# A change to a kernel

A Trainium2 kernel in Tile. Each change is traced through the code before it is run; then its result is given, and at the end why.

## The inputs

From the reference program:

~~~python
D_MODEL = 1024
BATCH = 1
SEQ = 1024
DEPTH = 2
BLOCK = 128
N_META = 16
PAD = BLOCK - N_META
EPS = 1e-6
HEAD_DIM = 64
SWA_HEADS = 8
SWA_KV_HEADS = 2
SWA_GROUP = SWA_HEADS // SWA_KV_HEADS
WINDOW = 128
SB_HEADS = 4
SB_SUB = 64
GLA_HEADS = 4
GLA_DK = 32
GLA_DV = 64
GLA_GATE_RANK = 16
GLA_TAU = 16.0
GLA_CHUNK = 16
SWA_WIDTH = SWA_HEADS * HEAD_DIM
SB_WIDTH = SB_HEADS * HEAD_DIM
GLA_WIDTH = GLA_HEADS * GLA_DV
MIX_WIDTH = SWA_WIDTH + SB_WIDTH + GLA_WIDTH
SWA_KV_WIDTH = SWA_KV_HEADS * HEAD_DIM
GLA_K_WIDTH = GLA_HEADS * GLA_DK
IN_COLS = (SWA_WIDTH + 2 * SWA_KV_WIDTH) + 3 * SB_WIDTH + (2 * GLA_K_WIDTH + GLA_WIDTH + GLA_GATE_RANK + GLA_WIDTH)
PEER_HEADS = 8
N_KEYS = 64
N_EXPERTS = N_KEYS * N_KEYS
PEER_DK = 256
PEER_HALF = PEER_DK // 2
PEER_TOPK = 16
kernel_name = "hymba_swa_stickbreak_gla_peer"
_drawn_inputs = setup_inputs
def setup_inputs(seed: int = 0) -> dict:
    key = jax.random.key(seed)
    ks = jax.random.split(key, 18)
    nrm = jax.random.normal
    f32 = jnp.float32
    return {
        "x": nrm(ks[0], (BATCH, SEQ, D_MODEL), f32),
        "meta_tokens": nrm(ks[1], (N_META, D_MODEL), f32),
        "attn_norm": 1.0 + 0.02 * nrm(ks[2], (DEPTH, D_MODEL), f32),
        "w_in": nrm(ks[3], (DEPTH, D_MODEL, IN_COLS), f32) * D_MODEL ** -0.5,
        "attn_sinks": 0.5 * nrm(ks[4], (DEPTH, SWA_HEADS), f32),
        "gla_gate_w2": nrm(ks[5], (DEPTH, GLA_GATE_RANK, GLA_K_WIDTH), f32) * GLA_GATE_RANK ** -0.5,
        "gla_gate_b": 0.1 * nrm(ks[6], (DEPTH, GLA_K_WIDTH), f32),
        "swa_out_norm": 1.0 + 0.02 * nrm(ks[7], (DEPTH, SWA_WIDTH), f32),
        "sb_out_norm": 1.0 + 0.02 * nrm(ks[8], (DEPTH, SB_WIDTH), f32),
        "gla_out_norm": 1.0 + 0.02 * nrm(ks[9], (DEPTH, GLA_WIDTH), f32),
        "w_out": nrm(ks[10], (DEPTH, MIX_WIDTH, D_MODEL), f32) * MIX_WIDTH ** -0.5,
        "ffn_norm": 1.0 + 0.02 * nrm(ks[11], (DEPTH, D_MODEL), f32),
        "peer_w_q": nrm(ks[12], (DEPTH, D_MODEL, PEER_HEADS * PEER_DK), f32) * D_MODEL ** -0.5,
        "peer_sub_keys": nrm(ks[13], (DEPTH, PEER_HEADS, 2, N_KEYS, PEER_HALF), f32) * PEER_HALF ** -0.5,
        "peer_u": nrm(ks[14], (DEPTH, N_EXPERTS, D_MODEL), f32) * D_MODEL ** -0.5,
        "peer_v": nrm(ks[15], (DEPTH, N_EXPERTS, D_MODEL), f32) * PEER_TOPK ** -0.5,
        "final_norm": 1.0 + 0.02 * nrm(ks[16], (D_MODEL,), f32),
    }
def setup_inputs(seed=0):
    import zlib
    import numpy as np
    out = dict(_drawn_inputs(seed))
    spreads = {}
    factors = {'attn_sinks': 64.0,
     'gla_gate_b': 2.862,
     'swa_out_norm': 9.594,
     'sb_out_norm': 11.098,
     'gla_out_norm': 18.236,
     'ffn_norm': 10.199,
     'final_norm': 23.303}
    for name, (base, spread) in spreads.items():
        noise = np.random.default_rng([zlib.crc32(name.encode()), seed]).standard_normal(out[name].shape)
        drawn = base * np.exp(spread * noise) if base else spread * noise
        out[name] = __import__('jax').numpy.asarray(drawn.astype(out[name].dtype))
    for name, factor in factors.items():
        out[name] = (out[name] * factor).astype(out[name].dtype)
    return out
~~~

## The kernel

This version passes the check below. Parts that the changes do not touch are left out, as marked.

~~~python
import contextlib
import itertools
import numpy as np
import concourse.bacc as _bacc
import concourse.bass as bass
import concourse.tile as tile
from concourse import mybir
from concourse._compat import with_exitstack
from concourse.bass_utils import run_bass_kernel_spmd as _run
from concourse.masks import make_identity
F32 = mybir.dt.float32
F32R = mybir.dt.float32r
F16 = mybir.dt.float16
BF16 = mybir.dt.bfloat16
U32 = mybir.dt.uint32
AF = mybir.ActivationFunctionType
ALU = mybir.AluOpType
AX = mybir.AxisListType
DEPTH = 2
BUD = 0.3
LAG = 1
EVERY = 24
HQ = 5
GLAG = 2
PR = 17
PEND = 29
QE = 31
WIDE = True
D = 1024
KT = 8
META = 16
T = 1024 + META
NEG = -1.0e30
EPS = 1e-6
GSC = float(2 ** 15)
STARTS = [0, 16, 24, 32, 40, 44, 48, 52] + list(range(56, 64))
# ... lines 37 to 39 left out
        self.meta = c0 < META
# ... lines 41 to 52 left out
def tile_trunk(ctx, tc, h0, w_pk, wgate, w2, glab, w_out, wqT, keysT, u_pk, v_w, sinks,
               n_attn, n_ffn, n_mix, n_fin, out):
    nc = tc.nc
    ACT, DVE, POOL, PE, SP = nc.scalar, nc.vector, nc.gpsimd, nc.tensor, nc.sync
    const = ctx.enter_context(tc.tile_pool(name="const", bufs=1))
    dram = ctx.enter_context(tc.tile_pool(name="scr", bufs=1, space=bass.MemoryType.DRAM))
    psum = ctx.enter_context(tc.tile_pool(name="ps", bufs=1, space=bass.MemoryType.PSUM))
    G_EL, HW = 32 * 528, KT * 272
    SPAN = [("qaT", 1088), ("qbT", 544), ("qcT", 272), ("kcT", 272), ("cum", 272), ("gr", 544), ("vc", 768), ("gl", 272)]
    place = {}
    NG = 10
    def lay(ar, plan, o, lim=None):
        for t, e, b in plan:
            e = (e + 7) // 8 * 8
            at = place.setdefault(t, [ar, [], 0])[1]
            while len(at) < b and (lim is None or o + e <= lim):
                at.append(o)
                o += e
        return o
    r0 = lay(0, [("whi", 1024, 2), ("wlo", 1024, 2), ("ah", 272, 4), ("al", 272, 4)], 0)
    HA, HB, HC = r0, r0 + HW, r0 - HW
    MIX = (r0 + 2 * HW, r0 + 3 * HW)
# ... lines 75 to 104 left out
    arenas = [const.tile([128, end_r], F32R, name="arena_r"), const.tile([128, max(end_p, end_a)], F32, name="arena")]
    wide = [("sel", 2), ("pc", 1), ("pp", 1), ("pmt", 1), ("osq", 1)]
    def widen():
        o = place["qaT0"][1][0]
        for t, n in wide:
            for i in range(n):
                place[t][1].append(o)
                o += 512
        assert o <= place["gl0"][1][0]
    def narrow():
        for t, n in wide:
            del place[t][1][-n:]
    def sb(shape, dt, tag, bufs=1):
        pl = place[tag]
        off = pl[1][pl[2] % len(pl[1])]
        pl[2] += 1
        n = 1
        for x in shape[1:]:
            n *= x
        words = (n * (2 if dt in (F16, BF16) else 4) + 3) // 4
        assert (dt == F32R) == (pl[0] == 0), tag
        a = arenas[pl[0]][0:shape[0], off:off + words]
        if dt not in (F32, F32R):
            a = a.bitcast(dt)
        a = a[:, 0:n]
        if len(shape) == 3:
            a = a.rearrange("p (a b) -> p a b", b=shape[2])
        elif len(shape) == 4:
            a = a.rearrange("p (a b c) -> p a b c", b=shape[2], c=shape[3])
        elif len(shape) == 5:
            a = a.rearrange("p (a b c d) -> p a b c d", b=shape[2], c=shape[3], d=shape[4])
        return a
    banks = [psum.tile([128, 512], F32, tag=f"b{i}", name=f"b{i}", bufs=1) for i in range(8)]
    rings = {}
    def set_rings(**kw):
        for tag, bs in kw.items():
            rings[tag] = [bs, 0]
    def ps1(tag="a"):
        r = rings[tag]
        r[1] += 1
        return banks[r[0][(r[1] - 1) % len(r[0])]]
    set_rings(d=(0, 1), o=(2,), a=(3, 4, 5, 6, 7), h=(0, 1, 6, 7), g=(2, 3), v=(4, 5, 6, 7, 2, 3))
    ident = const.tile([128, 128], F32, name="ident")
    make_identity(nc, ident)
    ident16 = const.tile([128, 128], F16, name="ident16")
    DVE.tensor_copy(ident16, ident)
    identb = const.tile([128, 128], BF16, name="identb")
    DVE.tensor_copy(identb, ident)
    ones = const.tile([128, 128], F32, name="ones")
    DVE.memset(ones, 1.0)
    zb = const.tile([128, 128], BF16, name="zb")
    DVE.memset(zb, 0.0)
    zf = const.tile([128, 1], F32, name="zf")
    DVE.memset(zf, 0.0)
    mc = const.tile([128, 128], F32, name="mc")
    POOL.affine_select(out=mc, in_=ones, pattern=[[1, 128]], compare_op=ALU.is_ge, fill=0.0, base=0,
                       channel_multiplier=-1)
    mp = const.tile([128, 128], F32, name="mp")
# ... lines 163 to 166 left out
    tri = const.tile([128, 128], U32, name="tri")
    DVE.tensor_copy(tri, trif)
    gm = const.tile([128, 16, 8], F32, name="gm")
# ... lines 170 to 174 left out
    blk2 = const.tile([128, 2], F32, name="blk2")
# ... lines 176 to 178 left out
    ind32 = const.tile([128, 32], F32, name="ind32")
# ... lines 180 to 185 left out
    rstA = const.tile([128, 272], F32, name="rstA")
    DVE.memset(rstA, 1.0)
    DVE.memset(rstA[:, 16:272].rearrange("p (b t) -> p b t", t=128)[:, :, 0:1], 0.0)
    mhalf = const.tile([128, 16], F32, name="mhalf")
    DVE.memset(mhalf, -0.5)
    g_attn = const.tile([128, DEPTH, KT], F32, name="g_attn")
    g_ffn = const.tile([128, DEPTH, KT], F32, name="g_ffn")
    g_mix = const.tile([128, DEPTH, KT], F32, name="g_mix")
    g_fin = const.tile([128, KT], F32, name="g_fin")
    sink_b = const.tile([128, DEPTH, 8], F32, name="sink_b")
    glab_sb = const.tile([128, DEPTH], F32, name="glab_sb")
    w2s = const.tile([32, DEPTH, 128], F32, name="w2s")
    def load_constants():
        SP.dma_start(w2s[0:16], w2.rearrange("l r c -> r l c"))
        SP.dma_start(w2s[16:32], w2.rearrange("l r c -> r l c"))
        SP.dma_start(glab_sb, glab)
        SP.dma_start(g_mix, n_mix)
        SP.dma_start(sink_b, sinks.rearrange("l h -> (l h)").unsqueeze(0).to_broadcast([128, 16]).rearrange(
            "p (l h) -> p l h", l=DEPTH))
        SP.dma_start(g_ffn, n_ffn)
        SP.dma_start(g_fin, n_fin)
    hv = [None] + [[dram.tile([128, T], F32, name=f"h{v}_{k}", tag=f"h{v}_{k}") for k in range(KT)]
# ... lines 208 to 210 left out
    def hload(ver, k, sp):
        ht = sb([128, 528], F32, "ht", 4)
        SP.dma_start(ht[:, 0:sp.w], hv[ver][k][:, sp.c0:sp.c1])
        return ht
    def hsq(ver, k, sp, ht):
        acc = sqs[ver][:, sp.c0:sp.c1]
        if k == 0:
            ACT.activation(acc, ht[:, 0:sp.w], AF.Square)
        else:
            sq = sb([128, 528], F32, "nsq", 2)
            ACT.activation(sq[:, 0:sp.w], ht[:, 0:sp.w], AF.Square)
            POOL.tensor_tensor(acc, acc, sq[:, 0:sp.w], op=ALU.add)
    def hupdate(ver, k, sp, ht, ps):
        w = sp.w
        DVE.tensor_tensor(ht[:, 0:w], ht[:, 0:w], ps, op=ALU.add)
        SP.dma_start(hv[ver][k][:, sp.c0:sp.c1], ht[:, 0:w])
        hsq(ver, k, sp, ht)
    QSPL = (POOL,)
    lo_eng = {"seq": [POOL], "i": 0}
    def split_on(*engines):
        lo_eng["seq"] = engines
    def split(src, hi, lo):
        ACT.activation(hi, src, AF.Copy)
        eng = lo_eng["seq"][lo_eng["i"] % len(lo_eng["seq"])]
        lo_eng["i"] += 1
        n = src.shape[1]
        parts = [(eng, 0, n)] if not isinstance(eng, tuple) else [(e, i * n // 2, (i + 1) * n // 2)
                                                                  for i, e in enumerate(eng)]
        for e, a, b in parts:
            e.tensor_tensor(lo[:, a:b], src[:, a:b], hi[:, a:b].bitcast(F32), op=ALU.subtract)
    def wload(src, n=1024):
        raw = sb([128, n], F32, "wraw", 4)
        SP.dma_start(raw, src)
        return raw
    def wtile(src, n=1024):
        raw = wload(src, n)
        n = raw.shape[1]
        hi = sb([128, n], F32R, "whi", 3)
        lo = sb([128, n], F32R, "wlo", 3)
        split(raw, hi, lo)
        return hi, lo
    class Rows:
        def __init__(self, halves):
            self.halves = halves
        def at(self, lo, k, o, w):
            c = self.halves[k // 4] + lo * (HW // 2) + k % 4 * 272 + o
            return arenas[0][:, c:c + w]
        def several(self, lo, k0, nk):
            c = self.halves[k0 // 4] + lo * (HW // 2) + k0 % 4 * 272
            return arenas[0][:, c:c + nk * 272].rearrange("p (k t) -> p k t", t=272)
    def dense(wsrc, x, sp, xo=0):
        wh, wl = wtile(wsrc)
        ps = ps1("d")[:, 0:sp.w]
        for k in range(KT):
            ks = slice(k * 128, (k + 1) * 128)
            for i, (wt, low) in enumerate(((wh, 0), (wh, 1), (wl, 0))):
                PE.matmul(ps, wt[:, ks], x.at(low, k, xo, sp.w), start=(k == 0 and i == 0),
                          stop=(k == KT - 1 and i == 2))
        return ps
    def rstd(ver, sp, sqk=None):
# ... lines 271 to 285 left out
        for a, b, m in grp:
            DVE.tensor_scalar(ms[0:m, a:b], ss[0:m, a:b], 1.0 / D, EPS, op0=ALU.mult, op1=ALU.add)
            POOL.tensor_tensor(rs[0:m, a:b], ms[0:m, a:b], mhalf[0:m, a:b], op=ALU.pow)
        ps = ps1("d")
# ... lines 290 to 296 left out
    def apply(ver, sp, g, x, rb, ks=range(KT), src=None):
        w = sp.w
        for k in ks:
            xt = sb([128, 528], F32, "ht")
            if src is None:
                SP.dma_start(xt[:, 0:w], hv[ver][k][:, sp.c0:sp.c1])
            DVE.scalar_tensor_tensor(xt[:, 0:w], xt[:, 0:w] if src is None else src[:, k], g[:, k:k + 1], rb[:, 0:w],
                                     op0=ALU.mult, op1=ALU.mult)
            xh = x.at(0, k, 0, w)
            ACT.activation(xh, xt[:, 0:w], AF.Copy)
            DVE.tensor_tensor(x.at(1, k, 0, w), xt[:, 0:w], xh.bitcast(F32), op=ALU.subtract)
    m_scr = [[dram.tile([128, KT * 128], F32, name=f"m{l}_{i}", tag=f"m{l}_{i}") for i in range(8)]
             for l in range(DEPTH)]
    def make_m(l, lo, hi):
        for i in range(lo, hi):
            wq = [wload(wqT[l, 2 * i + e]) for e in range(2)]
            kt = sb([128, 2, 64], F32, "kt", 2)
            SP.dma_start(kt, keysT[l][:, 2 * i:2 * i + 2, :])
            for half in range(2):
                ps = ps1("d")
# ... lines 317 to 325 left out
                ACT.activation(mk, tp, AF.Copy)
                SP.dma_start(m_scr[l][i][:, half * 512:half * 512 + 512], mk)
    class Layer:
        pass
    def slot(n):
        return (n + 2) % 6
    def attn_layer(l):
        L = Layer()
        L.kaT = sb([128, 768], F32, "kaT")
        L.kbT = sb([128, 2, T], F32, "kbT")
        L.va = sb([128, 6, 128], F32, "va")
        L.vb = sb([128, 9, 256], F32, "vb")
        L.S = sb([128, 256], F32, "S")
        L.last = l == DEPTH - 1
        return L
    def evac(dst, pss, sp, **kw):
        ACT.activation(dst[:, 0:sp.w], pss, AF.Copy, scale=kw.get("scale", 1.0))
    def proj_span(l, L, sp, x):
        A = Layer()
        w = sp.w
        A.sp = sp
        A.mo = mo = META if sp.meta else 0
        A.b0 = b0 = (sp.c0 + mo - META) // 128
        def proj(g):
            return dense(w_pk[l, g], x, sp)
# ... lines 351 to 372 left out
        A.qaT = sb([128, 4, 272], F32, "qaT" + pr)
        A.qbT = sb([128, 2, 272], F32, "qbT" + pr)
        A.qcT = sb([128, 272], F32, "qcT" + pr)
        A.kcT = sb([128, 272], F32, "kcT" + pr)
        A.cum = cum = sb([128, 272], F32, "cum" + pr)
        A.gr = sb([128, 2, 272], F32, "gr" + pr)
        A.vc = sb([128, 3, 256], F32, "vc" + pr)
        for i in range(2):
            evac(L.kbT[:, i, sp.c0:sp.c1], proj(i), sp)
        for i in range(2):
            evac(A.qbT[:, i], proj(2 + i), sp, scale=0.125)
        for i in range(2):
            vtrans(4 + i, L.vb, 128 * i, b0 + 1, False)
        yield A
        if sp.meta:
            POOL.memset(L.kaT[:, slot(-1) * 128:slot(-1) * 128 + 112], 0.0)
        evac(L.kaT[:, slot(b0) * 128 - mo:slot(b0) * 128 - mo + w], proj(6), sp)
        vtrans(7, L.va, 0, slot(b0), True)
        for i in range(4):
            evac(A.qaT[:, i], proj(8 + i), sp, scale=0.125)
        evac(A.kcT, proj(12), sp)
        evac(A.qcT, proj(13), sp, scale=32.0 ** -0.5)
        graw = sb([128, KT, 16], F32, "graw")
        SP.dma_start(graw, wgate[l])
        ghl = sb([128, KT, 32], F32R, "ghl")
        ACT.activation(ghl[:, :, 0:16], graw, AF.Copy)
# ... lines 399 to 403 left out
        A.gl = sb([32, 272], F32, "gl" + pr)
# ... lines 405 to 407 left out
        for i in range(2):
            pss = proj(16 + i)
            evac(A.gr[:, i], pss, sp)
        yield A
    def gla_gate(l, A):
        w = A.sp.w
        ps = ps1()
        PE.matmul(ps[:, 0:w], w2s[:, l, :], A.gl[:, 0:w], start=True, stop=True)
        A.la = la = sb([128, 272], F32, "la")
        A.lb = lb = sb([128, 272], F32, "lb")
        ACT.activation(la[:, 0:w], ps[:, 0:w], AF.Abs, bias=glab_sb[:, l:l + 1])
        ACT.activation(la[:, 0:w], la[:, 0:w], AF.Tanh, scale=0.5)
        DVE.tensor_scalar(lb[:, 0:w], ps[:, 0:w], glab_sb[:, l:l + 1], 0.0, op0=ALU.add, op1=ALU.min)
    def gla_setup(l, L, A):
        sp, mo, w, cum = A.sp, A.mo, A.sp.w, A.cum
        lb, la = A.lb, A.la
        DVE.tensor_tensor(lb[:, 0:w], lb[:, 0:w], la[:, 0:w], op=ALU.add)
        DVE.tensor_tensor_scan(cum[:, 0:w], rstA[:, 16 - mo:16 - mo + w], lb[:, 0:w], 0.0, op0=ALU.mult, op1=ALU.add)
        c4 = cum[:, mo:mo + 256]
        q4 = A.qcT[:, mo:mo + 256]
        k4 = A.kcT[:, mo:mo + 256]
        A.fac = fac = sb([128, 8, 128], F32, "fac")
        A.fl8 = sb([128, 2, 256], F32, "fl8")
        POOL.memset(A.fl8, 0.0)
        def lev(a, Lw):
            return a.rearrange("p (g a l) -> p g a l", a=2, l=Lw)
        def facv(i, Lw):
            return fac[:, i, :].rearrange("p (g l) -> p g l", l=Lw)
        for li, Lw in enumerate((64, 32, 16, 8)):
            cv = lev(c4, Lw)
            ref = cv[:, :, 0, Lw - 1:Lw].to_broadcast([128, 128 // Lw, Lw])
            DVE.tensor_tensor(facv(2 * li, Lw), ref, cv[:, :, 0, :], op=ALU.subtract)
            DVE.tensor_tensor(facv(2 * li + 1, Lw), cv[:, :, 1, :], ref, op=ALU.subtract)
        ACT.activation(fac, fac, AF.Exp, scale=1.0 / 16.0)
        for li, Lw in enumerate((64, 32, 16)):
            DVE.tensor_tensor(facv(2 * li, Lw), facv(2 * li, Lw), lev(k4, Lw)[:, :, 0, :], op=ALU.mult)
            DVE.tensor_tensor(facv(2 * li + 1, Lw), facv(2 * li + 1, Lw), lev(q4, Lw)[:, :, 1, :], op=ALU.mult)
        DVE.tensor_tensor(facv(7, 8), facv(7, 8), lev(q4, 8)[:, :, 1, :], op=ALU.mult)
        for e in range(2):
            DVE.tensor_tensor(lev(A.fl8[:, e], 8)[:, e::2, 0, :], facv(6, 8)[:, e::2], lev(k4, 8)[:, e::2, 0, :],
                              op=ALU.mult)
        A.qin = qin = sb([128, 256], F32, "qin", 2)
        ACT.activation(qin, c4, AF.Exp, scale=1.0 / 16.0)
        DVE.tensor_tensor(qin, qin, q4, op=ALU.mult)
        A.kin = kin = sb([128, 272], F32, "kin", 2)
        cb = c4.rearrange("p (b t) -> p b t", t=128)
        DVE.tensor_tensor(kin[:, mo:mo + 256].rearrange("p (b t) -> p b t", t=128),
                          cb[:, :, 127:128].to_broadcast([128, 2, 128]), cb, op=ALU.subtract)
        if sp.meta:
            DVE.tensor_tensor(kin[:, 0:16], cum[:, 15:16].to_broadcast([128, 16]), cum[:, 0:16], op=ALU.subtract)
        ACT.activation(kin[:, 0:w], kin[:, 0:w], AF.Exp, scale=1.0 / 16.0)
        DVE.tensor_tensor(kin[:, 0:w], kin[:, 0:w], A.kcT[:, 0:w], op=ALU.mult)
        A.dt = sb([128, 2], F32, "dt", 2)
        ACT.activation(A.dt.unsqueeze(2), cb[:, :, 127:128], AF.Exp, scale=1.0 / 16.0)
        if sp.meta and not L.last:
            A.vmeta = sb([16, 128], F32, "vmeta")
            SP.dma_start(A.vmeta, L.va[112:128, slot(-1), :])
        A.mix = Rows(MIX)
    def tq_of(A, n):
        return 0 if n < 0 else A.mo + (n - A.b0) * 128
    def post(l, A, src, k0, nk, b0, nb, m, t0, gate=False, scale=1.0, eps=None):
        w = nb * nk * m
        sq = sb([128, 512], F32, "osq")
        mt = sb([128, 512], F32, "pmt")
        ACT.activation(mt[:, 0:w], src, AF.Copy, scale=scale)
        ACT.activation(sq[:, 0:w], src, AF.Square, scale=scale)
        n = nb * nk
        ss = ps1()
        for j in range(n):
            PE.matmul(ss[0:m, 2 * j:2 * j + 2], sq[:, j * m:(j + 1) * m], blk2, start=True, stop=True)
        ms = sb([128, 8], F32, "oms")[0:m, 0:2 * n]
        if eps is None:
            DVE.tensor_scalar(ms, ss[0:m, 0:2 * n], 1.0 / 64, EPS, op0=ALU.mult, op1=ALU.add)
        else:
            DVE.scalar_tensor_tensor(ms, ss[0:m, 0:2 * n], 1.0 / 64, eps, op0=ALU.mult, op1=ALU.add)
        POOL.tensor_tensor(ms, ms, mhalf[0:m, 0:2 * n], op=ALU.pow)
        rs = ps1()
        for j in range(n):
            for e in range(2):
                PE.matmul(rs[64 * e:64 * e + 64, j * m:(j + 1) * m],
                          ms[:, 2 * j + e:2 * j + e + 1].to_broadcast([m, 64]), ident[0:m, 0:m], start=True, stop=True)
        def v4(a):
            return a[:, 0:w].rearrange("p (b k q) -> p b k q", k=nk, q=m)
        if gate:
            DVE.tensor_tensor(mt[:, 0:w], mt[:, 0:w], rs[:, 0:w], op=ALU.mult)
            DVE.tensor_tensor(v4(mt)[:, 0], v4(mt)[:, 0], A.gr[:, :, t0:t0 + m], op=ALU.mult)
        else:
            for k in range(nk):
                DVE.scalar_tensor_tensor(v4(mt)[:, :, k], v4(mt)[:, :, k], g_mix[:, l, k0 + k:k0 + k + 1],
                                         v4(rs)[:, :, k], op0=ALU.mult, op1=ALU.mult)
        def dst(lo):
            return A.mix.several(lo, k0, nk)[:, :, t0:t0 + nb * m].rearrange("p k (b q) -> p b k q", q=m)
        ACT.activation(dst(0), v4(mt), AF.Copy)
        A.done = DVE.tensor_tensor(dst(1), v4(mt), dst(0).bitcast(F32), op=ALU.subtract).ins
    def swa(l, L, A, n):
        meta = n < 0
        m = META if meta else 128
        tq = tq_of(A, n)
        prev, cur = slot(n - 1), slot(n)
        ks = [(0, slot(-1) * 128 + 112, 16)] if meta else [(0, prev * 128, 256)] if cur == prev + 1 else [
            (0, prev * 128, 128), (128, cur * 128, 128)]
        svs = []
        eps = sb([128, 8], F32, "eps")[0:m]
        for kh in range(2):
# ... lines 512 to 544 left out
            ACT.activation(es_, es_, AF.Exp)
            DVE.tensor_tensor(den, den, es_, op=ALU.add)
            DVE.scalar_tensor_tensor(eps[:, 4 * kh:4 * kh + 4], den, EPS, den, op0=ALU.mult, op1=ALU.mult)
            svs.append(sv)
            yield
        oT = None
        for kh, sv in enumerate(svs):
# ... lines 552 to 554 left out
            tv = tp.rearrange("p (i q) -> p i q", i=4)
            if oT is None:
                oT = ps1()
            ov = oT[:, 0:4 * m].rearrange("p (k q) -> p k q", k=4)[:, 2 * kh:2 * kh + 2]
            vh = slice(kh * 64, kh * 64 + 64)
            pc = sb([128, 4, 128], F32, "pc")
            if meta:
                ACT.activation(pc[0:16, :, 0:16], tv[0:16, :, 0:16], AF.Copy)
                for e in range(2):
                    PE.matmul(ov[64 * e:64 * e + 64], A.vmeta[0:16, vh], pc[0:16, e::2, 0:16], start=True, stop=True)
            else:
                pp = sb([128, 4, 128], F32, "pp")
                DVE.tensor_tensor(pp, tv, mp.unsqueeze(1).to_broadcast([128, 4, 128]), op=ALU.mult)
                DVE.tensor_tensor(pc, tv, mc.unsqueeze(1).to_broadcast([128, 4, 128]), op=ALU.mult)
                for e in range(2):
                    PE.matmul(ov[64 * e:64 * e + 64], L.va[:, prev, vh], pp[:, e::2, :], start=True, stop=False)
                for e in range(2):
                    PE.matmul(ov[64 * e:64 * e + 64], L.va[:, cur, vh], pc[:, e::2, :], start=False, stop=True)
        post(l, A, oT[:, 0:4 * m], 0, 4, 0, 1, m, tq, eps=eps)
    def sbreak(l, L, A, n, oT):
        meta = n < 0
        m = META if meta else 128
# ... lines 577 to 589 left out
        for p in range(2):
            carry = [None, None]
            om = None
            for ci in range(nch):
# ... lines 594 to 597 left out
                for e in range(2):
                    pb = slice(64 * e, 64 * e + 64)
                    z = ps1()
                    PE.matmul(z[0:m, 0:wd], A.qbT[pb, p, tq:tq + m], L.kbT[pb, p, lo:hi], start=True, stop=not has_d)
                    if has_d:
                        PE.matmul(z[0:m, d0 - lo:wd], identb[0:m, 0:m], negT[0:m, 0:m], start=False, stop=True)
                    keep = sb([128, 24 if meta else 514], F32, "keep" + mt)
                    beta = sb([128, 16 if meta else 512], F32, "beta" + mt)
                    ACT.activation(beta[0:m, 0:wd], z[0:m, 0:wd], AF.Tanh, scale=0.5)
                    ACT.activation(keep[0:m, 0:wd], beta[0:m, 0:wd], AF.Copy, bias=0.5, scale=-0.5)
                    if carry[e] is None:
                        POOL.memset(keep[0:m, wd:wd + 1], 1.0)
                    else:
                        POOL.tensor_copy(keep[0:m, wd:wd + 1], carry[e])
                    DVE.tensor_tensor_scan(keep[0:m, 0:wd][:, ::-1], keep[0:m, 0:wd][:, ::-1],
                                           zf[0:m, 0:1].to_broadcast([m, wd]), keep[0:m, wd:wd + 1],
                                           op0=ALU.mult, op1=ALU.add)
                    DVE.scalar_tensor_tensor(beta[0:m, 0:wd], beta[0:m, 0:wd], 1.0, keep[0:m, 1:wd + 1],
                                             op0=ALU.add, op1=ALU.mult)
                    if lo > 0:
                        cr = sb([128, 1], F32, "carry")
# ... lines 619 to 625 left out
                while o < hi:
                    bl.append((o - lo, 128, (o - META) // 128 + 1))
                    o += 128
                yield
                aTs = []
                s0 = 1 if lo == 0 else 0
# ... lines 632 to 636 left out
                    tv = tp.rearrange("p (b q) -> p b q", b=4)
                    if s0:
                        DVE.tensor_copy(aT[0:16, 0, 0:m], tv[0:16, 0, 0:m])
                    if len(bl) > s0:
                        if e:
                            ACT.activation(aT[:, s0:len(bl), :], tv[:, s0:len(bl), :], AF.Copy)
                        else:
                            DVE.tensor_copy(aT[:, s0:len(bl), :], tv[:, s0:len(bl), :])
                    aTs.append(aT)
                if meta:
                    om = ps1()
                    ov = om[:, 0:16]
                else:
                    ov = oT[:, (n - A.b0) * 256 + p * 128:(n - A.b0) * 256 + p * 128 + 128]
                for j, (o, kw, vi) in enumerate(bl):
                    for e in range(2):
                        h = 2 * p + e
                        PE.matmul(ov[64 * e:64 * e + 64, :], L.vb[0:kw, vi, h * 64:h * 64 + 64], aTs[e][0:kw, j, 0:m],
                                  start=meta, stop=meta)
                if meta:
                    DVE.tensor_copy(A.osm[:, p, :], ov)
                yield
    def gla(l, L, A, n, outp=True):
        meta = n < 0
        m = META if meta else 128
        bi = 0 if meta else n - A.b0
        t0 = tq_of(A, n)
        B = 16 if meta else 8
        nch = m // B
        vi = 0 if meta else bi + 1
        if outp:
            cc = A.cum[:, t0:t0 + m].rearrange("p (c s) -> p c s", s=B)
            qq = A.qcT[:, t0:t0 + m].rearrange("p (c s) -> p c s", s=B)
            dp = ps1()
            for e in range(B // 8):
                E = sb([128, 1024], F32, "E")
                Ev = E[:, 0:8 * m].rearrange("p (t c s) -> p t c s", t=8, s=B)
                shp = [128, 8, nch, B]
                c8 = cc[:, :, 8 * e:8 * e + 8].rearrange("p c t -> p t c").unsqueeze(3).to_broadcast(shp)
                q8 = qq[:, :, 8 * e:8 * e + 8].rearrange("p c t -> p t c").unsqueeze(3).to_broadcast(shp)
                POOL.tensor_tensor(Ev, c8, cc.unsqueeze(1).to_broadcast(shp), op=ALU.subtract)
                ACT.activation(Ev, Ev, AF.Exp, scale=1.0 / 16.0)
                Em = Ev.rearrange("p t c s -> p t (c s)")
                DVE.scalar_tensor_tensor(Em, Em, 1.0, A.kcT[:, t0:t0 + m].unsqueeze(1).to_broadcast([128, 8, m]),
                                         op0=ALU.min, op1=ALU.mult)
                DVE.tensor_tensor(Ev, Ev, q8, op=ALU.mult)
                yield
                for j in range(4):
                    PE.matmul(dp[32 * j:32 * j + 32, 2 * e * m:2 * e * m + 2 * m], ind32, Em[:, j::4, :],
                              start=True, stop=True)
            nt = B // 4
            dT = sb([128, 512], F32, "Am")
            ACT.activation(dT[:, 0:nt * m], dp[:, 0:nt * m], AF.Copy)
            if not meta:
                facq = sb([128, 4, 4, 64], F32, "E")
                POOL.tensor_tensor(facq, A.fac[:, 1:8:2, bi * 64:bi * 64 + 64].unsqueeze(1).to_broadcast(
                    [128, 4, 4, 64]), ind.unsqueeze(2).unsqueeze(3).to_broadcast([128, 4, 4, 64]), op=ALU.mult)
            dd = ps1()
            for g in range(nt):
                PE.transpose(dd[0:m, g * 128:g * 128 + 128], dT[:, g * m:g * m + m], ident)
            if not meta:
                rp = ps1()
                id4 = identb.unsqueeze(1).to_broadcast([128, 4, 128])
                PE.matmul(rp, zb, id4, start=True, stop=False)
                rv = rp.rearrange("p (h t) -> p h t", h=4)
                rect = []
                for li, Lw in enumerate((64, 32, 16)):
                    for g in range(64 // Lw):
                        fo = bi * 64 + g * Lw
                        r0, c0 = 2 * Lw * g, 2 * Lw * g + Lw
                        rect.append((r0, Lw, c0, Lw, A.fac[:, 2 * li, fo:fo + Lw], facq[:, :, li, g * Lw:(g + 1) * Lw]))
                for g in range(8):
                    fo = bi * 128 + g // 2 * 32
                    rect.append((g // 2 * 32, 32, 16 * g + 8, 8, A.fl8[:, g % 2, fo:fo + 32],
                                 facq[:, :, 3, g * 8:g * 8 + 8]))
                rect.sort(key=lambda r: -r[1] * 1000 + r[0] % 64 // 32)
                for r0, rw, c0, cw, lt, rt in rect:
                    PE.matmul(rv[r0:r0 + rw, :, c0:c0 + cw], lt, rt, start=False, stop=False)
                PE.matmul(rp, zb, id4, start=False, stop=True)
            Am = sb([128, 4, 128], F32, "Am")
            Av = Am[0:m, :, 0:m].rearrange("p h (c t) -> p h c t", t=B)
            msk = mc[0:16, 0:16].unsqueeze(1) if meta else gm
            DVE.tensor_tensor(Av, msk.unsqueeze(1).to_broadcast([m, 4, nch, B]),
                              dd[0:m, 0:nt * 128].rearrange("p (t x) -> p x t", x=32)[:, 0:4, :].unsqueeze(2)
                              .to_broadcast([m, 4, nch, B]), op=ALU.mult)
            if not meta:
                DVE.tensor_tensor(Am, Am, rv, op=ALU.add)
            op = ps1()
            ov = op[:, 0:2 * m].rearrange("p (k q) -> p k q", k=2)
            for p in range(2):
                if not meta:
                    PE.matmul(ov[:, p, :], L.S[:, p * 128:p * 128 + 128], A.qin[:, bi * 128:bi * 128 + 128],
                              start=True, stop=False)
                for e in range(2):
                    h = 2 * p + e
                    PE.matmul(ov[64 * e:64 * e + 64, p, :], A.vc[0:m, vi, h * 64:h * 64 + 64], Am[0:m, h, 0:m],
                              start=meta, stop=True)
            post(l, A, op[:, 0:2 * m], 6, 2, bi, 1, m, t0, gate=True)
        tp = ps1()
        PE.transpose(tp[0:m, 0:128], A.kin[:, t0:t0 + m], ident)
        ki = sb([128, 128], F32, "ki")
        ACT.activation(ki[0:m], tp[0:m, 0:128], AF.Copy)
        kvp = ps1()
        PE.matmul(kvp[:, 0:256], ki[0:m, :], A.vc[0:m, vi, :], start=True, stop=True)
        km = sb([128, 256], F32, "km") if not meta else L.S
        DVE.tensor_tensor(km.rearrange("p (h v) -> p h v", h=4), kvp[:, 0:256].rearrange("p (h v) -> p h v", h=4),
                          ind.unsqueeze(2).to_broadcast([128, 4, 64]), op=ALU.mult)
        if not meta:
            DVE.scalar_tensor_tensor(L.S, L.S, A.dt[:, bi:bi + 1], km, op0=ALU.mult, op1=ALU.add)
    def braided(*gens):
        gens = list(gens)
        while gens:
            for g in list(gens):
                if next(g, gens) is gens:
                    gens.remove(g)
                else:
                    yield
    def turns(*gens):
        for g in gens:
            yield from g
    def braid(*gens):
        for _ in braided(*gens):
            pass
    def attn_span(l, L, A):
        w = A.sp.w
        blist = [A.b0, A.b0 + 1]
        meta = A.sp.meta and not L.last
        id4 = identb.unsqueeze(1).to_broadcast([128, 4, 128])
        for i in range(2):
            sg = sb([128, 272], F32, "osq")
            ACT.activation(sg[:, 0:w], A.gr[:, i, 0:w], AF.Tanh, scale=0.5)
            DVE.tensor_scalar(sg[:, 0:w], sg[:, 0:w], 0.5, 0.5, op0=ALU.mult, op1=ALU.add)
            DVE.scalar_tensor_tensor(A.gr[:, i, 0:w], sg[:, 0:w], g_mix[:, l, 6 + i:7 + i], A.gr[:, i, 0:w],
                                     op0=ALU.mult, op1=ALU.mult)
        gla_gate(l, A)
        DVE.tensor_scalar(A.la[:, 0:w], A.la[:, 0:w], 0.5, 0.5, op0=ALU.mult, op1=ALU.add)
        ACT.activation(A.la[:, 0:w], A.la[:, 0:w], AF.Ln)
        gla_setup(l, L, A)
        if A.sp.meta:
            if meta:
                A.osm = sb([128, 2, 16], F32, "osm")
                braid(sbreak(l, L, A, -1, None), swa(l, L, A, -1))
                post(l, A, A.osm.rearrange("p k q -> p (k q)"), 4, 2, 0, 1, META, 0, scale=0.5)
            braid(gla(l, L, A, -1, meta))
        def stick():
            oT = ps1("o")
            PE.matmul(oT, zb, id4, start=True, stop=False)
            yield from braided(*[sbreak(l, L, A, n, oT) for n in blist])
            PE.matmul(oT, zb, id4, start=False, stop=True)
            post(l, A, oT, 4, 2, 0, 2, 128, A.mo, scale=0.5)
        W = turns(*[swa(l, L, A, n) for n in blist])
        H = turns(*[gla(l, L, A, n) for n in blist])
        S = stick()
        braid(S, S, H, W)
    def out_span(l, L, A):
        sp = Span(META, A.sp.c1) if (A.sp.meta and L.last) else A.sp
        for j in range(KT):
            ht = hload(2 * l, j, sp)
            ps = dense(w_out[l, j], A.mix, sp, sp.c0 - A.sp.c0)
            hupdate(2 * l + 1, j, sp, ht, ps)
    def ramp(shape, tag, parts):
        a = sb(shape, F16, tag)
        for o, n, base, step in parts:
            POOL.iota(a[:, o:o + n], pattern=[[step, n], [0, shape[2]]], base=base, channel_multiplier=0,
                      allow_small_or_imprecise_dtypes=True)
        return a
    yall = arenas[0][:, r0:r0 + 4 * HW].rearrange("p (s x) -> p s x", s=2)
    def peer_setup(qa, qb):
        P = Layer()
        P.sp = sp = Span(qa.c0, qb.c1)
        P.parts = [(0, qa), (qa.w, qb)]
        P.merge = qa.w == qb.w
        P.mS = sb([128, 5, 128], F16, "mS")
        P.rS = sb([128, 5, 128], F16, "rS")
        P.gS = sb([128, 5, 128], F32, "gS")
        P.s = [None] * 4
        P.ns = 4 if len(sp.tiles) == 4 else 3
        P.mT = sb([128, 528], F16, "mT")
        P.rT = sb([128, 528], F16, "rT")
        P.gh = sb([128, 528], F16, "gh")
        P.gl = sb([128, 528], F16, "glo")
        P.rows = P.gated = 0
        P.wide = False
        return P
    def yv(half, lo, k, o, w):
        c = k // 4 * HW + lo * (HW // 2) + k % 4 * 272 + o
        return yall[:, :, c:c + w] if half is None else yall[:, half, c:c + w]
    def scores(l, P, c, halves, ring):
        sp = P.sp
        his, los = [], []
        for kh in range(2):
            raw = sb([128, 1024], F32, "wraw")
            for i in range(2):
                SP.dma_start(raw[:, i * 512:(i + 1) * 512], m_scr[l][2 * c + i][:, kh * 512:(kh + 1) * 512])
            hi = sb([128, 1024], F32R, "whi")
            lo = sb([128, 1024], F32R, "wlo")
# ... lines 833 to 835 left out
        nt = len(sp.tiles)
        if P.s[c] is None:
            P.s[c] = sb([128, P.ns, nt, 4, 64], F32, "s")[:, c % P.ns]
            if sp.meta:
                POOL.memset(P.s[c][:, 0], 0.0)
        for j, (o, m) in enumerate(sp.tiles):
            half = 1 if o >= P.parts[1][0] else 0
            if half not in halves:
                continue
            oo = o - P.parts[half][0]
# ... lines 846 to 852 left out
    def route(*args):
        for _ in route_steps(*args):
            pass
    def route_steps(P, c, startT, pidxT):
        nt = len(P.sp.tiles)
        ng = 2 * nt
        def top16(s, val, idx):
            DVE.max(val[:, 0:8], s)
            DVE.max_index(idx[:, 0:8], val[:, 0:8], s)
            DVE.match_replace(s, val[:, 0:8], s, -3.0e38)
            DVE.max(val[:, 8:16], s)
            DVE.max_index(idx[:, 8:16], val[:, 8:16], s)
        V = sb([128, 5, 4, 16], F32, "V")
        I = sb([128, 5, 4, 16], U32, "I")
        for j in range(nt):
            for a in range(4):
                top16(P.s[c][:, j, a, :], V[:, j, a], I[:, j, a])
                yield 0.7
        Vg = V[:, 0:nt].rearrange("p j (h q) n -> p (j h) q n", q=2)
        Ig = I[:, 0:nt].rearrange("p j (h q) n -> p (j h) q n", q=2)
        C = sb([128, NG, 64], F32, "C")[:, 0:ng]
        DVE.tensor_tensor(C[:, :, 0:16], Vg[:, :, 0, 0:1].to_broadcast([128, ng, 16]), Vg[:, :, 1, 0:16], op=ALU.add)
        DVE.tensor_tensor(C[:, :, 16:40].rearrange("p g (a b) -> p g a b", b=8),
                          Vg[:, :, 0, 1:4].unsqueeze(3).to_broadcast([128, ng, 3, 8]),
                          Vg[:, :, 1, 0:8].unsqueeze(2).to_broadcast([128, ng, 3, 8]), op=ALU.add)
        DVE.tensor_tensor(C[:, :, 40:56].rearrange("p g (a b) -> p g a b", b=4),
                          Vg[:, :, 0, 4:8].unsqueeze(3).to_broadcast([128, ng, 4, 4]),
                          Vg[:, :, 1, 0:4].unsqueeze(2).to_broadcast([128, ng, 4, 4]), op=ALU.add)
        DVE.tensor_tensor(C[:, :, 56:64], Vg[:, :, 0, 8:16], Vg[:, :, 1, 0:1].to_broadcast([128, ng, 8]), op=ALU.add)
        yield 1.1
        W = sb([128, NG, 16], F32, "W")[:, 0:ng]
        J = sb([128, NG, 16], U32, "J")[:, 0:ng]
        for g in range(ng):
            top16(C[:, g, :], W[:, g], J[:, g])
            yield 0.7
        gsl = P.gS[:, 0:nt, 32 * c:32 * c + 32]
        mx = sb([128, NG], F32, "rmx")[:, 0:ng]
        DVE.tensor_copy(mx, W[:, :, 0])
        DVE.tensor_tensor(W, W, mx.unsqueeze(2).to_broadcast([128, ng, 16]), op=ALU.subtract)
        ACT.activation(W, W, AF.Exp)
        sr = sb([128, NG], F32, "rsr")[:, 0:ng]
        DVE.tensor_reduce(sr, W, axis=AX.X, op=ALU.add)
        DVE.reciprocal(sr, sr)
        DVE.tensor_tensor(gsl.rearrange("p j (h s) -> p j h s", s=16), W.rearrange("p (j h) s -> p j h s", h=2),
                          sr.rearrange("p (j h) -> p j h", h=2).unsqueeze(3).to_broadcast([128, nt, 2, 16]),
                          op=ALU.mult)
        yield 1.3
        def t16(tag):
            return sb([128, 16, NG], F16, tag)[:, :, 0:ng]
        def sw(a):
            return a.rearrange("p s g -> p g s")
# ... lines 904 to 907 left out
        DVE.tensor_scalar(tb, cf, 40.0, -4.0, op0=ALU.is_ge, op1=ALU.mult)
        DVE.scalar_tensor_tensor(ta, ta, 15.0, tb, op0=ALU.add, op1=ALU.add)
        DVE.tensor_scalar(tb, cf, 56.0, -3.0, op0=ALU.is_ge, op1=ALU.mult)
        DVE.tensor_tensor(ta, ta, tb, op=ALU.add)
        DVE.tensor_copy(qi, sw(ta))
        DVE.tensor_tensor(qi, qi, J, op=ALU.bitwise_and)
# ... lines 914 to 918 left out
        sh = [128, 16, 16, ng]
        yield 2.0
        for idx, table, cmp, cst, dst in ((cf, dl, ALU.is_ge, startT, fi), (qf, i1, ALU.is_equal, pidxT, tb)):
            X = sb([128, 16, 16, NG], F16, "X")[:, :, :, 0:ng]
            DVE.tensor_tensor(X, idx.unsqueeze(2).to_broadcast(sh), cst[:, :, 0:ng].unsqueeze(1).to_broadcast(sh),
                              op=cmp)
            yield 1.4
            DVE.tensor_tensor(X, X, table.unsqueeze(1).to_broadcast(sh), op=ALU.mult)
            yield 1.4
            n = 8
            while n > 1:
                DVE.tensor_tensor(X[:, :, 0:n, :], X[:, :, 0:n, :], X[:, :, n:2 * n, :], op=ALU.add)
                n //= 2
            DVE.tensor_tensor(dst, X[:, :, 0, :], X[:, :, 1, :], op=ALU.add)
            yield 1.4
        fj = tb
        DVE.tensor_scalar(ta, fj, 32.0, None, op0=ALU.is_ge)
        dm = P.mS[:, 0:nt, 32 * c:32 * c + 32].rearrange("p j (h s) -> p s j h", s=16)
        dr = P.rS[:, 0:nt, 32 * c:32 * c + 32].rearrange("p j (h s) -> p s j h", s=16)
        DVE.scalar_tensor_tensor(fi, fi, 2.0, ta, op0=ALU.mult, op1=ALU.add)
        DVE.tensor_copy(dm, fi.rearrange("p s (j h) -> p s j h", h=2))
        DVE.scalar_tensor_tensor(ta, ta, -32.0, fj, op0=ALU.mult, op1=ALU.add)
        DVE.tensor_copy(dr, ta.rearrange("p s (j h) -> p s j h", h=2))
    def after(ins):
        return contextlib.nullcontext() if ins is None else tc.issue_after(ins)
    def cuts(P, halves):
        if len(halves) == 2 and P.merge:
            return [(None, 0, P.sp.w)]
        return [(h, P.parts[h][0], P.parts[h][1].w) for h in halves]
    def hidden(l, P, G, lo, hi, ring, cst=None, end=32, behind=()):
        cs = cuts(P, (0, 1))
        behind = list(behind)
        for r in range(lo, hi):
            wh, wl = wtile(u_pk[l, r])
            pss = [ps1(ring)[:, 0:w] for h, o, w in cs]
            for k in range(KT):
                ks = slice(k * 128, (k + 1) * 128)
                for i, (wt, low) in enumerate(((wh, 0), (wh, 1), (wl, 0))):
                    with after(behind[-1 - GLAG] if k + i == 0 and len(behind) > GLAG else None):
                        for ps, (h, o, w) in zip(pss, cs):
                            PE.matmul(ps, wt[:, ks], yv(h, low, k, 0, w // 2 if h is None else w),
                                      start=(k == 0 and i == 0), stop=(k == KT - 1 and i == 2))
            for ps, (h, o, w) in zip(pss, cs):
                n = min(max(P.gated - o, 0), w)
# ... lines 963 to 969 left out
            done = None
            while cst and P.gated < P.sp.w and P.gated * (end - lo) < P.sp.w * (r + 1 - lo):
                done = gates(P, G, *cst)
            if cst:
                behind.append(done)
    def slots(P):
        sp = P.sp
        for j, (o, m) in enumerate(sp.tiles):
# ... lines 978 to 982 left out
            tg = ps1("g")
            last = PE.transpose(tg[:, 0:m], P.gS[0:m, j, :], ident[0:m, 0:m])
            ACT.activation(P.gh[:, o:o + m], tg[:, 0:m], AF.Copy, scale=GSC)
            DVE.scalar_tensor_tensor(P.gl[:, o:o + m], tg[:, 0:m], GSC, P.gh[:, o:o + m], op0=ALU.mult,
                                     op1=ALU.subtract)
        return last.ins
    def gates(P, G, iotaM, iotaR):
        t0 = P.gated
        def v4(a, n):
            return a[:, t0:t0 + 16].rearrange("p (b t) -> p b t", t=4).unsqueeze(2).to_broadcast([128, 4, n, 4])
        Lh = sb([128, 4, 128, 4], F16, "L", 2)
        DVE.tensor_tensor(Lh, iotaM.unsqueeze(1).to_broadcast([128, 4, 128, 4]), v4(P.mT, 128), op=ALU.is_equal)
        R = sb([128, 3, 4, 32, 4], F16, "R", 2)
# ... lines 996 to 1004 left out
        if P.wide:
            for u in range(2):
                ps = ps1("g")
                for i in range(8 * u, 8 * u + 8):
                    b, t = i // 4, i % 4
                    last = PE.matmul(ps[:, i % 8 * 64:i % 8 * 64 + 64].rearrange("p (a r) -> p a r", a=2), Lh[:, b, :, t],
                              R[:, 1:3, b, :, t], start=True, stop=True)
                pv = ps.rearrange("p (t a r) -> p a r t", a=2, r=32)
# ... lines 1013 to 1030 left out
    def values(*args, **kw):
        for _ in values_steps(*args, **kw):
            pass
# ... lines 1034 to 1063 left out
    negT = const.tile([128, 128], BF16, name="negT")
# ... lines 1065 to 1070 left out
    def first(q):
        for k in range(KT):
            hsq(0, k, quarters[q], hload(0, k, quarters[q]))
    XR = [Rows((HA, HB)), Rows((HC, HA)), Rows((HB, HC)), Rows((HA, HB))]
    Y = [XR[0], Rows(MIX)]
# ... lines 1076 to 1087 left out
    L = attn_layer(0)
# ... lines 1089 to 1092 left out
    A = next(pr)
# ... lines 1094 to 1097 left out
    for l in range(DEPTH):
# ... lines 1099 to 1101 left out
        P = peer_setup(qs[0], qs[1])
        for q in range(4):
# ... lines 1104 to 1125 left out
            if q < 3:
                A = nA
# ... lines 1128 to 1132 left out
        G = sb([128, 32, 528], F32, "G")
# ... lines 1134 to 1149 left out
        Q = peer_setup(qs[2], qs[3])
# ... lines 1151 to 1185 left out
        if more:
            values(l, Q, G, (0, 1), 0, 4)
            L = attn_layer(l + 1)
            pr = proj_span(l + 1, L, quarters[0], XR[0])
            A = next(pr)
# ... lines 1191 to 1201 left out
        for sp in qs[0:2]:
# ... lines 1203 to 1209 left out
        for half, (o, sp) in enumerate(Q.parts):
# ... lines 1211 to 1221 left out
def _layout(x, meta_tokens, attn_norm, w_in, attn_sinks, gla_gate_w2, gla_gate_b, swa_out_norm, sb_out_norm,
            gla_out_norm, w_out, ffn_norm, peer_w_q, peer_sub_keys, peer_u, peer_v, final_norm):
    A = np.ascontiguousarray
# ... lines 1225 to 1240 left out
    def pk(g):
        return np.asarray(g).reshape(DEPTH, KT, 128).transpose(2, 0, 1)
    mix = np.concatenate([np.asarray(swa_out_norm), np.asarray(sb_out_norm), np.asarray(gla_out_norm)], axis=1)
# ... lines 1244 to 1248 left out
def kernel(**inputs):
# ... lines 1250 to 1253 left out
    for name, a in arrays:
        aps.append(nc.dram_tensor(f"in_{name}_dram", a.shape, mybir.dt.from_np(a.dtype), kind="ExternalInput").ap())
        feeds[f"in_{name}_dram"] = a
    out = nc.dram_tensor("out_0_dram", (KT, 128, 1024), F32, kind="ExternalOutput").ap()
# ... lines 1258 to 1263 left out
~~~

## The check

Each version is built for the chip and then run in the instruction-level simulator with its race detector on. The run must end, and the outputs must be finite and agree with the reference within bounds. A version can fail by a data race, a semaphore race, a deadlock, NaN or inf, wrong values, a read of memory that it has not written, or a refusal by the build. The simulator fills memory that was never written with NaN and refuses most reads of bytes that still belong to an earlier tile. Tile gives a tile its slot at its first write; tiles of one tag take their slots in the order in which the code first writes them, while other ready work may be reordered; a deadlock over slots is found when the kernel is built.

## Change 1, to the kernel above

~~~diff
--- before.py
+++ after.py
@@ -438,6 +438,7 @@
             ref = cv[:, :, 0, Lw - 1:Lw].to_broadcast([128, 128 // Lw, Lw])
             DVE.tensor_tensor(facv(2 * li, Lw), ref, cv[:, :, 0, :], op=ALU.subtract)
             DVE.tensor_tensor(facv(2 * li + 1, Lw), cv[:, :, 1, :], ref, op=ALU.subtract)
+        yield
         ACT.activation(fac, fac, AF.Exp, scale=1.0 / 16.0)
         for li, Lw in enumerate((64, 32, 16)):
             DVE.tensor_tensor(facv(2 * li, Lw), facv(2 * li, Lw), lev(k4, Lw)[:, :, 0, :], op=ALU.mult)
@@ -446,6 +447,7 @@
         for e in range(2):
             DVE.tensor_tensor(lev(A.fl8[:, e], 8)[:, e::2, 0, :], facv(6, 8)[:, e::2], lev(k4, 8)[:, e::2, 0, :],
                               op=ALU.mult)
+        yield
         A.qin = qin = sb([128, 256], F32, "qin", 2)
         ACT.activation(qin, c4, AF.Exp, scale=1.0 / 16.0)
         DVE.tensor_tensor(qin, qin, q4, op=ALU.mult)
@@ -459,10 +461,6 @@
         DVE.tensor_tensor(kin[:, 0:w], kin[:, 0:w], A.kcT[:, 0:w], op=ALU.mult)
         A.dt = sb([128, 2], F32, "dt", 2)
         ACT.activation(A.dt.unsqueeze(2), cb[:, :, 127:128], AF.Exp, scale=1.0 / 16.0)
-        if sp.meta and not L.last:
-            A.vmeta = sb([16, 128], F32, "vmeta")
-            SP.dma_start(A.vmeta, L.va[112:128, slot(-1), :])
-        A.mix = Rows(MIX)
     def tq_of(A, n):
         return 0 if n < 0 else A.mo + (n - A.b0) * 128
     def post(l, A, src, k0, nk, b0, nb, m, t0, gate=False, scale=1.0, eps=None):
@@ -762,32 +760,41 @@
         blist = [A.b0, A.b0 + 1]
         meta = A.sp.meta and not L.last
         id4 = identb.unsqueeze(1).to_broadcast([128, 4, 128])
-        for i in range(2):
-            sg = sb([128, 272], F32, "osq")
-            ACT.activation(sg[:, 0:w], A.gr[:, i, 0:w], AF.Tanh, scale=0.5)
-            DVE.tensor_scalar(sg[:, 0:w], sg[:, 0:w], 0.5, 0.5, op0=ALU.mult, op1=ALU.add)
-            DVE.scalar_tensor_tensor(A.gr[:, i, 0:w], sg[:, 0:w], g_mix[:, l, 6 + i:7 + i], A.gr[:, i, 0:w],
-                                     op0=ALU.mult, op1=ALU.mult)
-        gla_gate(l, A)
-        DVE.tensor_scalar(A.la[:, 0:w], A.la[:, 0:w], 0.5, 0.5, op0=ALU.mult, op1=ALU.add)
-        ACT.activation(A.la[:, 0:w], A.la[:, 0:w], AF.Ln)
-        gla_setup(l, L, A)
-        if A.sp.meta:
+        A.mix = Rows(MIX)
+        if meta:
+            A.osm = sb([128, 2, 16], F32, "osm")
+            A.vmeta = sb([16, 128], F32, "vmeta")
+            SP.dma_start(A.vmeta, L.va[112:128, slot(-1), :])
+        def stick():
             if meta:
-                A.osm = sb([128, 2, 16], F32, "osm")
-                braid(sbreak(l, L, A, -1, None), swa(l, L, A, -1))
+                yield from sbreak(l, L, A, -1, None)
                 post(l, A, A.osm.rearrange("p k q -> p (k q)"), 4, 2, 0, 1, META, 0, scale=0.5)
-            braid(gla(l, L, A, -1, meta))
-        def stick():
             oT = ps1("o")
             PE.matmul(oT, zb, id4, start=True, stop=False)
             yield from braided(*[sbreak(l, L, A, n, oT) for n in blist])
             PE.matmul(oT, zb, id4, start=False, stop=True)
             post(l, A, oT, 4, 2, 0, 2, 128, A.mo, scale=0.5)
-        W = turns(*[swa(l, L, A, n) for n in blist])
-        H = turns(*[gla(l, L, A, n) for n in blist])
-        S = stick()
-        braid(S, S, H, W)
+        def window():
+            for n in [-1] * meta + blist:
+                yield from swa(l, L, A, n)
+        def linear():
+            gla_gate(l, A)
+            DVE.tensor_scalar(A.la[:, 0:w], A.la[:, 0:w], 0.5, 0.5, op0=ALU.mult, op1=ALU.add)
+            ACT.activation(A.la[:, 0:w], A.la[:, 0:w], AF.Ln)
+            pass
+            yield from gla_setup(l, L, A)
+            for i in range(2):
+                sg = sb([128, 272], F32, "osq")
+                ACT.activation(sg[:, 0:w], A.gr[:, i, 0:w], AF.Tanh, scale=0.5)
+                DVE.tensor_scalar(sg[:, 0:w], sg[:, 0:w], 0.5, 0.5, op0=ALU.mult, op1=ALU.add)
+                DVE.scalar_tensor_tensor(A.gr[:, i, 0:w], sg[:, 0:w], g_mix[:, l, 6 + i:7 + i], A.gr[:, i, 0:w],
+                                         op0=ALU.mult, op1=ALU.mult)
+            pass
+            if A.sp.meta:
+                yield from gla(l, L, A, -1, meta)
+            for n in blist:
+                yield from gla(l, L, A, n)
+        braid(window(), stick(), linear())
     def out_span(l, L, A):
         sp = Span(META, A.sp.c1) if (A.sp.meta and L.last) else A.sp
         for j in range(KT):
~~~

### Trace

1. The diff in order.
 - `gla_setup` gains two `yield`s (after the `fac` differences, after the `fl8` products) and becomes a generator.
 - Its tail drops `vmeta` and `A.mix`. Both move to the top of `attn_span`, with `A.osm`.
 - `stick()` takes in `sbreak(-1)` and the meta `post`.
 - `window()` runs `swa` for -1 and both blocks.
 - `linear()` holds the gate, the setup, the `sg` gating of `A.gr`, then `gla` for -1 and the blocks.
 - `braid(S, S, H, W)` becomes `braid(window(), stick(), linear())`.
 - Touched: tags `osm`, `vmeta`, `osq`, `la`, `lb`, `fac`, `fl8`, `E`; PSUM ring `a` on banks 3 to 7 and ring `o` on bank 2.

2. `vmeta`. It is filled by `SP.dma_start(A.vmeta, L.va[112:128, slot(-1), :])`. `slot(-1)` is 1, and blocks 0 and 1 use slots 2 and 3. The old code read the same rows after the gate, with no printed write of `L.va` between the two points. Its reader is `swa(-1)`, in `window()`, traced after the copy. The condition is unchanged. Closed.

3. `A.mix = Rows(MIX)` only names columns, and every `post` comes later. The call `yield from gla_setup(l, L, A)` really runs the generator. Its results `fac`, `fl8`, `qin`, `kin`, `dt` are all made before the first `gla`. The `sg` loop also ends before any `post` with `gate=True` reads `A.gr`. Closed.

4. Shared buffers. `osq` is used by `sg` and by `post`, and `pmt` and `oms` by `post`. Each use sits between two yields, so no other generator is traced in the middle. `eps` crosses yields, but only `window()` allocates it, one block at a time. `E` crosses yields only inside `linear()`. The address plan of the tags is partly in left-out lines (`place`), so aliasing between tags is not judged.

5. PSUM. `ps1` hands out `banks[r[0][(r[1] - 1) % len(r[0])]]`; nothing marks a bank as busy. Ring `a` has five entries, so a bank comes round on the fifth later call. Tile orders the accesses to a bank in traced order, but it does not keep the earlier contents. Which ring `a` banks hold data across a yield?
 - `swa`, second loop: `oT`, `tp`, `post`'s `ss` and `rs`, with no printed yield. `oT` is read into `mt` and `sq` before the ring wraps. Closed.
 - `sbreak`: `z` is consumed before the yield. The meta `om` is copied to `A.osm` before the next yield. Closed.
 - `stick`'s `oT` is on ring `o`, bank 2, outside ring `a`. Closed.
 - `gla`: `dp = ps1()` comes before a loop that yields. This needs a run by hand.

6. `gla` for a block: B = 8, so `range(B // 8)` makes one trip. The yield precedes the matmuls with `start=True`, and the `dT` copy follows them without a yield. Nothing live sits in `dp` across the yield. Another generator may have used that bank meanwhile, but by step 5 it holds nothing across a yield. Closed for blocks.

7. `gla` for meta: B = 16, m = 16, two trips. Trip e = 0 yields, then writes `dp[..., 0:32]`. Trip e = 1 builds `E`, yields, then writes `dp[..., 32:64]`. Only then does `dT` copy columns 0:64. So columns 0:32 are live across the second yield. Before the change this ran as `braid(gla(l, L, A, -1, meta))` alone, and no other call to `ps1` fell in that gap.

8. Rounds now, layer 0, first span, order window, stick, linear, by printed yields:
 - Round 1: `swa(-1)` kh 0; `sbreak(-1)` p 0 scores; gate and `fac` differences.
 - Round 2: `swa(-1)` kh 1; p 0 values; `fac` and `fl8`.
 - Round 3: rest of `swa(-1)` with its `post`, then `swa(0)` kh 0; p 1 scores; `qin`, `kin`, `sg`, then `gla(-1)` takes `dp` and yields at e = 0.
 - Round 4: `swa(0)` kh 1; p 1 values; `linear` writes `dp` columns 0:32, builds the second `E`, yields.
 - Round 5: `window` finishes `swa(0)`: `oT`, two `tp`, `ss`, `rs`, five calls, then `swa(1)` kh 0. `stick` runs its meta `post` (`ss`, `rs`), opens bank 2 and starts the block scores with two `z`. Only then does `linear` write columns 32:64 and read 0:64.

9. Does round 5 reach `dp`'s bank? `window` alone makes five calls before its next scores, and five consecutive calls visit banks 3, 4, 5, 6 and 7 once each. So `dp`'s bank is handed out whatever the counter was. Each of these users writes from column 0: `oT`, `tp` and `rs` write 512 columns, `ss` eight columns on 128 partitions. Some of columns 0:32 are therefore replaced on every schedule.

10. Could left-out lines of `swa` (512 to 544, 552 to 554) or `sbreak` shift this? Extra yields would move the rounds. By the printed ones `stick` takes four banks in that round by itself, so one bank taken by `window` reaches the fifth. The left-out bodies hold unseen `tp` calls, taken as one each from the use of `tv`. The e = 1 matmuls use `start=True` on columns 32:64; per the Trainium skill that clears bits, not data, so they do not restore columns 0:32.

11. Effect. `dT` columns 0:32 hold the e = 0 products, the diagonal terms of meta queries 0 to 7. With them replaced by transposed weights, outputs, sums or scales of other heads, `dd`, `Am` and the meta GLA output are wrong but finite. `post` normalises them by a real power, so no infinity is forced. The result goes to `A.mix` and the meta rows of h, then into layer 1's keys, values and GLA state, which the real tokens read.

12. Other kinds of failure. The bank accesses are known to Tile, which orders those of two engines by its own semaphores and keeps TensorE pairs in queue order, so neither a race nor a collision between engines follows. No tile slot is added, since `sb` hands out fixed ranges. No new operand breaks an engine rule.

13. Forecast: the certain fault is the reuse of `dp`'s bank during the second meta yield. The kernel should end with finite numbers that differ from the reference. What remains open is whether corrupted meta rows move the outputs past the bound, and any left-out yield.

Verdict before the run: it gives wrong values (chance of passing: 9 in 100).

### Result

The version produced NaN or inf.

~~~text
NonfiniteError: dt.float32@b5_70_set:[[512, 128], [1, 32]]_acted has 256 nonfinite elements, 6.25%
~~~

## Trying a fix

Steps 7 to 9 found this fault; step 11 wrongly excluded infinity. `b5`, 128 by 32, fits `op[:, 0:2 * m]` in meta `post`. Likely `z`'s -1e30 reaches query 4 of four heads, and `Square` overflows: 4 x 64 = 256. No yield may split `dp`'s writes.

~~~diff
--- before.py
+++ after.py
@@ -679,5 +679,6 @@
                                          op0=ALU.min, op1=ALU.mult)
                 DVE.tensor_tensor(Ev, Ev, q8, op=ALU.mult)
-                yield
+                if e == 0:
+                    yield
                 for j in range(4):
                     PE.matmul(dp[32 * j:32 * j + 32, 2 * e * m:2 * e * m + 2 * m], ind32, Em[:, j::4, :],
~~~

After the first trip's pause, both halves of `dp` are written and copied to `dT` in one traced stretch, so no other generator takes its bank between them. Blocks keep their one pause, and no slot or byte is added. The second `E` simply follows the first in order. The remaining risk is an overlap of tags in the left-out address plan, which the new interleaving could expose; it weighs less than the matching count. Chance of passing: 80 in 100.

The patched version passed the check.

The run confirms that closing the gap between `dp`'s two writes clears the failure; it does not show that `z` wrote the bad values, which rests partly on left-out lines, and the patched version was not run on a chip. The patch cures the fault and gives up one turn for other generators during meta. "No yield may split `dp`'s writes" is too strict: copying each half to `dT` before the next yield would also keep it out of the reused bank.

## Why change 1 failed

The deciding rule is in the code: `ps1` hands out banks by count and reserves none, so data in ring `a` must be read out before later draws, by any generator, reach its bank again. Before the change, `braid(gla(l, L, A, -1, meta))` ran alone. A chip would be harmed too (not run): per the Trainium skill's PSUM page, `start=True` clears bits and leaves data outside the output unchanged.

The trace in hindsight. Steps 7 to 9 reached the cause; step 11 went wrong. Its "are wrong but finite" can stand for `dd`, `Am` and the meta output that enters `post`; the false step is "`post` normalises them by a real power, so no infinity is forced". It looked at the power, not at the square before it.

The printed code has `NEG = -1.0e30` and `ACT.activation(sq[:, 0:w], src, AF.Square, scale=scale)`, and it adds `negT` to `z` by a matmul; the lines that fill `negT` are left out, so that it holds `NEG` is inferred. Step 8 already placed two block `z` tiles in round 5, ahead of `linear`'s turn, but step 9's list of overwriters named only `oT`, `tp`, `rs` and `ss`. Putting `z` in that list and following a masked score through `Am` would have led to about 1e60 in the square, beyond fp32.

Step 11's list of likely contents was therefore incomplete, and step 13's "should end with finite numbers", with the verdict of wrong values, was false. Step 13's doubt about the output bound did not matter, since the check stopped at an intermediate.

To carry over. When a generator holds a bank from a counted ring across a yield, count all draws from that ring in the gap; if they can reach the bank, its data can be overwritten. To tell wrong values from infinity, follow the largest value they can leave there, mask constants included, through every later operation that can overflow, such as a square.
